# A change to a kernel

A Trainium2 kernel in raw Bass. Each change is traced through the code before it is run; then its result is given, and at the end why.

## The inputs

From the reference program:

~~~python
D_MODEL = 1024
BATCH = 1
SEQ = 256
DEPTH = 2
DEC_BATCH = 8
DEC_SEQ = 8
PAST_LEN = 2048
PAGE_SIZE = 128
N_META = 16
SSD_EXPAND = 2
D_INNER = SSD_EXPAND * D_MODEL
HEAD_DIM = 64
N_HEADS = D_INNER // HEAD_DIM
N_GROUPS = 4
D_STATE = 128
CONV_K = 4
CONV_DIM = D_INNER + 2 * N_GROUPS * D_STATE
CHUNK = 128
POOL_WINDOWS = (2, 4, 8, 16)
N_POOL_GROUPS = 4
POOL_DIM = D_MODEL
POOL_GROUP_DIM = POOL_DIM // N_POOL_GROUPS
MAX_WIN = 16
D_FF = ((8 * D_MODEL // 3 + 127) // 128) * 128
IN_COLS = D_INNER + CONV_DIM + N_HEADS + POOL_DIM + 2 * D_MODEL
EPS = 1e-6
kernel_name = 'hybrid_ssd_pool_macaron_decode_step'
~~~

The reference program's inputs, by name, type and shape:

~~~text
x_prompt: float32 [1, 256, 1024]
x_sample: float32 [8, 8, 1024]
state_ssm: float32 [2, 8, 32, 64, 128]
state_conv: float32 [2, 8, 3, 3072]
state_pool: float32 [2, 8, 15, 1024]
meta_tokens: float32 [16, 1024]
ln_ffn1_pre: float32 [2, 1024]
ln_ffn1_post: float32 [2, 1024]
ffn1_w_in: float32 [2, 1024, 5632]
ffn1_w_out: float32 [2, 2816, 1024]
ln_mix_pre: float32 [2, 1024]
ln_mix_post: float32 [2, 1024]
w_in: float32 [2, 1024, 8224]
conv_w: float32 [2, 4, 3072]
conv_b: float32 [2, 3072]
dt_bias: float32 [2, 32]
a_log: float32 [2, 32]
d_skip: float32 [2, 32]
ssd_norm: float32 [2, 2048]
w_ssd_branch: float32 [2, 2048, 1024]
pool_w: float32 [2, 4, 256, 256]
pool_scale: float32 [2, 1024]
w_pool_branch: float32 [2, 1024, 1024]
w_out: float32 [2, 1024, 1024]
ln_ffn2_pre: float32 [2, 1024]
ln_ffn2_post: float32 [2, 1024]
ffn2_w_in: float32 [2, 1024, 5632]
ffn2_w_out: float32 [2, 2816, 1024]
~~~

## The kernel

This version passes the check below. Parts that the changes do not touch are left out, as marked.

~~~python
from contextlib import ExitStack
import concourse.bass as bass
from concourse import mybir
from concourse.alu_op_type import AluOpType as ALU
ACT = mybir.ActivationFunctionType
F32 = mybir.dt.float32
F32R = mybir.dt.float32r
P = 128
D_MODEL, D_FF, D_INNER, DEPTH = 1024, 2816, 2048, 2
N_HEADS, HEAD_DIM, N_GROUPS, D_STATE = 32, 64, 4, 128
SEQS, STEPS, N_META, SEQ = 8, 8, 16, 256
CONV_K, MAX_WIN = 4, 16
EPS = 1e-6
KD, KF, KI = D_MODEL // P, D_FF // P, D_INNER // P
SAMPLE = SEQS * STEPS
T = SAMPLE + N_META + SEQ
CHUNKS = [(0, SAMPLE + N_META), (SAMPLE + N_META, P), (SAMPLE + N_META + P, P)]
NXBC = KI + 2 * N_GROUPS
HIST = CONV_K - 1
CSTRIDE = STEPS + HIST
CW = SEQS * CSTRIDE + HIST + N_META + SEQ
CP = SEQS * CSTRIDE
PHIST = MAX_WIN - 1
PSTRIDE = STEPS + PHIST
PW = SEQS * PSTRIDE + PHIST + N_META + SEQ
PP = SEQS * PSTRIDE
CKEEP = HIST * (SEQS + 1)
PKEEP = PHIST * (SEQS + 1)
UT = 8
RING = 4
OUT_UNITS = 3
AHEAD = 2
G_F1A, G_F1B, G_MA, G_MB, G_F2A, G_F2B = (KD * i for i in range(6))
G_SSD = 6 * KD
G_D = G_SSD + KI
G_PS = G_D + KI
G_CB = G_PS + KD
G_CW = G_CB + NXBC
G_DTB = G_CW + CONV_K * NXBC
G_AL = G_DTB + N_HEADS
NPAR = G_AL + N_HEADS
C_ID = 0
# ... lines 43 to 46 left out
C_ONE = C_LAT0 + P
C_META = C_ONE + P
C_SEL = C_META + P
C_BLK = C_SEL + N_HEADS
C_CNT = C_BLK + SEQS
NCON = C_CNT + 4 * PHIST
N_G = 2 * (2 * KF + KD) + 1 + 2 * N_GROUPS + 2 * KI + 3 * KD + KD + 2 * KD + KD
N_A = 3 * KD
N_B = 2 * KF + KI + 3 * KD
N_HI = N_A + N_B
N_VAL = 2 * KF + KI + 5 * KD
N_GATE = 2 * KF + KI + 2 * KD
N_SQ = 3 * KD + 3 * KD + KI
N_SUM = 3 * KD
N_XSUM = 3 * (KD - 1)
N_STAT = 7
N_PBT = 2
ST_F1A, ST_F1B, ST_MA, ST_Y, ST_MB, ST_F2A, ST_F2B = range(N_STAT)
V_F1, V_X1, V_Y = KD, KD + KF, 2 * KD + KF
V_U = V_Y + KI
V_MG, V_X2, V_F2 = V_U + KD, V_U + 2 * KD, V_U + 3 * KD
H_F1, H_X1, H_Y = KD, KD + KF, 2 * KD + KF
H_U = H_Y + KI
H_PW, H_MG, H_X2, H_F2 = (H_U + KD * i for i in range(1, 5))
S_F1, S_X1, S_Y = KD, 2 * KD, 3 * KD
S_WO, S_X2, S_F2 = (S_Y + KI + KD * i for i in range(3))
MASKED = -30000.0
PW_UNITS = (2, 1, 1)
PHASES = {
# ... lines 76 to 79 left out
U0, M0 = {}, {}
UNITS = N_M = 0
for _name, (_u, _m) in PHASES.items():
    U0[_name], M0[_name] = UNITS, N_M
    UNITS, N_M = UNITS + _u, N_M + _m
assert N_M == N_G and UNITS % RING == 0 and SEQS == UT
def z_at(t, last):
    return 2 * t + (1 if last else 2)
def slot_of(phase, n):
    return (U0[phase] + n) % RING
TILES_PER_GROUP = KI // N_GROUPS
XS_BANK, Z_BANK = 1, 0
CB_BANK = [(g + 2) % N_GROUPS for g in range(N_GROUPS)]
U_BANK, GATE_BANK, SB_BANK = 1, 2, 3
SO = SEQS * P + P
DK = 3 * N_HEADS
def rep(ap, n, at):
    v = ap.unsqueeze(at)
    shape = list(v.shape)
    shape[at] = n
    return v.broadcast_to(shape)
def seqs(ap, stride):
    return ap.rearrange("p (b s) -> p b s", s=stride)
def build(nc, x_in, wts, par_in, con_in, own_dram, cst_in, pst_in, ssm_in, y_out, ssm_out, conv_out, pool_out):
    with ExitStack() as ctx:
        def sb(name, shape, dt=F32):
            return ctx.enter_context(nc.sbuf_tensor(name, shape, dt))
        def sem(name):
            return ctx.enter_context(nc.semaphore(name))
# ... lines 109 to 121 left out
        bc = sb("bc", [P, 2 * N_GROUPS, T])
# ... lines 123 to 129 left out
        acc = sb("acc", [P, T])
        rpre = sb("rpre", [P, T])
        rpost = sb("rpost", [P, T])
        t_a = sb("t_a", [P, RING, T])
        t_b = sb("t_b", [P, RING, T])
        sq = sb("sq", [P, RING, T])
        xp = sb("xp", [P, CW])
# ... lines 137 to 145 left out
        eab = sb("eab", [P, 2, T])
        class Carve:
            def __init__(self, ap):
                self.ap, self.at = ap, 0
            def take(self, *shape, rows=P):
                n = 1
                for d in shape:
                    n *= d
                v = self.ap[0:rows, self.at:self.at + n]
                self.at += n
                if len(shape) > 1:
                    names = "abc"[:len(shape)]
                    v = v.rearrange(f"p ({' '.join(names)}) -> p {' '.join(names)}", **dict(zip(names, shape)))
                return v
        def flat(t):
            return t[:, :, :].rearrange("p a b -> p (a b)")
        c = Carve(flat(fo))
        cb = c.take(N_GROUPS, T)
        pst = c.take(2, P)
# ... lines 165 to 171 left out
        xs = t_b[:, 2:4, :]
# ... lines 173 to 181 left out
        xdt = c.take(3, P)
# ... lines 183 to 188 left out
        gb = [ctx.enter_context(nc.psum_tensor(f"gb{i}", [P, 512], F32)) for i in range(RING)]
        kb = [ctx.enter_context(nc.psum_tensor(f"kb{i}", [P, 512], F32)) for i in range(4)]
# ... lines 191 to 205 left out
        gate_done = sem("gate_ready")
        val_in = sem("value_ready")
        sum_done = sem("square_of_output_summed")
        sq_done = sem("square_ready")
# ... lines 210 to 214 left out
        cv_in = sem("conv_sum_ready")
# ... lines 216 to 232 left out
        e_exp = sem("decay_per_channel_ready")
        st_dec = sem("states_decayed")
        xt_full = sem("x_transposed")
        xd_done = sem("xdt_ready")
        b_ready = sem("group_b_in_place")
        bm_ready = sem("group_b_apart")
        m_done = sem("masked_cb_ready")
        cs_full = sem("chunk_states_ready")
        p_done = sem("states_chained")
        y_full = sem("y_products_ready")
        y_read = sem("y_products_read")
        su_full = sem("sample_update_ready")
        so_done = sem("new_states_ready")
        so_free = sem("new_states_stored")
        st_landed = sem("states_landed")
        s_ph = sem("pool_history_landed")
# ... lines 249 to 253 left out
        def cc(c, n=P, rows=P):
            return con[0:rows, c:c + n]
        def tri(c):
            return (C_TRI0 if c == 0 else C_TRI1)
# ... lines 258 to 260 left out
            def unit(u, slot):
                sp_.wait_ge(w_rawfree, u + 1)
                sp_.dma_start(wraw[:, slot, :], wts[u, :, :]).then_inc(w_landed[slot], 16)
            def units(L, u0, u1):
                with sp_.Fori(u0 // RING, u1 // RING) as i:
                    for s in range(RING):
                        unit(L * UNITS + RING * i + s, s)
# ... lines 268 to 276 left out
        def _(pool):
            pool.sem_inc(w_rawfree, RING)
            def lo(u, s):
                pool.wait_ge(w_hi, u + 1)
                pool.tensor_tensor(wlo[:, s, :], wraw[:, s, :], whi[:, s, :].bitcast(F32), ALU.subtract).then_inc(w_lo, 1)
                pool.wait_ge(w_lo, u + 1)
                pool.sem_inc(w_rawfree, 1)
            def ahead(L, u):
                lo(L * UNITS + u + AHEAD, (u + AHEAD) % RING)
            def run(L, u0, u1):
                n = (u1 - u0) // RING
                with pool.Fori(0, n) as i:
                    for s in range(RING):
                        lo(L * UNITS + u0 + AHEAD + RING * i + s, (u0 + AHEAD + s) % RING)
                for u in range(u0 + n * RING, u1):
                    ahead(L, u)
            def sum_x(L, u, n, s0):
                ahead(L, u)
                for k in range(1, KD):
                    pool.wait_ge(sq_done, L * N_SQ + s0 + k + 1)
                    if k == 1:
                        pool.tensor_tensor(acc[:, :], sq[:, 0, :], sq[:, 1, :], ALU.add).then_inc(x_sum, 1)
                        ahead(L, u + 1)
                    else:
                        pool.wait_ge(x_sum, L * N_XSUM + n * (KD - 1) + k - 1)
                        pool.tensor_tensor(acc[:, :], acc[:, :], sq[:, k % RING, :], ALU.add).then_inc(x_sum, 1)
            def ssd_step(L, t, q, last):
                u = U0["ssd"] + 2 * t
                if not last:
                    lo(L * UNITS + u + 1 + AHEAD, slot_of("ssd", 2 * q + 1 + AHEAD))
                pool.wait_ge(dec_done, L + 1)
                pool.wait_ge(st_landed, 16 * (L * KI + t) + 16)
                pool.wait_ge(so_free, 16 * (L * KI + t) + 16)
                ds_ = dec[:, 2 * DK:].rearrange("p (b h) -> p b h", b=SEQS)[:, :, bass.ds(2 * t, 2)]
                pool.tensor_tensor(so[:, 0:SEQS * P].rearrange("p (b h d) -> p b h d", b=SEQS, h=2),
                                   st[:, :].rearrange("p (b h d) -> p b h d", b=SEQS, h=2), rep(ds_, HEAD_DIM, 3), ALU.mult).then_inc(st_dec, 1)
                lo(L * UNITS + U0["ssd"] + z_at(t, last) + AHEAD, slot_of("ssd", z_at(q + 2, last) + AHEAD))
            for s in range(AHEAD):
                lo(s, s)
            pool.wait_ge(s_con, 32)
            pool.tensor_copy(maskr[:, :], own_in[:, 0:2 * P])
            pool.tensor_copy(identr[:, :], cc(C_ID))
            pool.tensor_copy(halfr[0:HEAD_DIM, :], own_in[0:HEAD_DIM, 2 * P:4 * P]).then_inc(consts, 1)
            for L in range(DEPTH):
                sum_x(L, 0, 0, 0)
# ... lines 322 to 333 left out
        def _(act):
            act.sem_inc(xbc_done, 1)
            def load_x(half):
                k = slice(KD // 2 * half, KD // 2 * (half + 1))
                act.dma_start(x[:, k, :], x_in[:, k, :]).then_inc(s_x[half], 16)
            load_x(0)
            act.dma_start(par[:, :, :], par_in).then_inc(s_x[0], 16)
            def split(u, slot):
                act.wait_ge(w_free, u + 1)
                act.activation(whi[:, slot, :], wraw[:, slot, :], ACT.Copy).then_inc(w_hi, 1)
            def ahead(L, phase, n, step=0):
                slot = slot_of(phase, n + AHEAD)
                u = L * UNITS + step + (U0[phase] + n + AHEAD)
                at = L * (UNITS // RING * 16) + step * (16 // RING) + (U0[phase] + n + AHEAD - slot) * (16 // RING) + 16
                act.wait_ge(w_landed[slot], at)
                split(u, slot)
            def root(L, n):
                act.wait_ge(stat_full, L * N_STAT + n + 1)
                e = 1 if n in (ST_F1B, ST_F2B) else 0
                scale = (4.0 if e else 1.0) / (D_INNER if n == ST_Y else D_MODEL)
                act.activation(rtok[:, 0, :], kb[1][:, 0:3], ACT.Sqrt, bias=eps[:, e:e + 1], scale=scale).then_inc(sd_done, 1)
            def split_x(L, gain, n, v0, phase):
                ahead(L, phase, 0)
                for k in range(KD):
                    act.wait_ge(val_in, L * N_VAL + v0 + k + 1)
                    act.activation(ahi[:, k, :], x[:, k, :], ACT.Copy, scale=par[:, L, gain + k:gain + k + 1]).then_inc(hi_done, 1)
                    if k >= RING:
                        act.wait_ge(x_sum, L * N_XSUM + n * (KD - 1) + max(1, k - RING))
                    act.activation(sq[:, k % RING, :], x[:, k, :], ACT.Square).then_inc(sq_done, 1)
                    if k == 1:
                        ahead(L, phase, 1)
            def ffn_in(L, ph_, v0):
                m0 = M0[ph_]
                def group(i, first):
# ... lines 368 to 370 left out
                    for q in range(2):
                        if not first:
                            ahead(L, ph_, 2 * q, RING * i)
                        act.wait_ge(g_out, L * N_G + m0 + RING * i + 2 * q + 1 + RING)
                        act.activation(t_b[:, 2 * q, :], t_a[:, 2 * q, :], ACT.Silu).then_inc(gate_done, 1)
                        if not first:
                            ahead(L, ph_, 2 * q + 1, RING * i)
                        act.wait_ge(val_in, L * N_VAL + v0 + 2 * i + q + 1)
                        act.activation(bhi[:, 2 * i + q, :], t_b[:, 2 * q + 1, :], ACT.Copy).then_inc(hi_done, 1)
                group(0, True)
                with act.Fori(1, KF // 2) as i:
                    group(i, False)
            def out_squares(L, ph_, units):
                with act.Fori(0, KD // RING) as i:
                    for j in range(RING):
                        for s in range(units):
                            ahead(L, ph_, units * j + s, RING * units * i)
                        act.wait_ge(g_out, L * N_G + M0[ph_] + RING * i + j + 1 + RING)
                        act.activation(sq[:, j, :], fo[:, RING * i + j, :], ACT.Square).then_inc(sq_done, 1)
            def silu_xbc(L, c, dst, side, bank):
                cv = gb[bank][:, 0:CW - HIST]
                act.wait_ge(cso_done, L * NXBC + c + 1)
                act.dma_start(conv_out[L * NXBC + c, :, :], cso[:, side, :]).then_inc(cso_free[side], 16)
                act.wait_ge(cv_in, L * NXBC + c + 1)
                bias = par[:, L, bass.ds(G_CB + c, 1)]
                act.activation(seqs(dst[:, 0:SAMPLE], STEPS), seqs(cv[:, 0:CP], CSTRIDE)[:, :, 0:STEPS], ACT.Silu, bias=bias)
                act.activation(dst[:, SAMPLE:T], cv[:, CP:CW - HIST], ACT.Silu, bias=bias).then_inc(xbc_done, 1)
            def head_rows(L, t):
                for h in range(2):
                    ins = act.activation(rx[:, h, :], ss[:, :].bitcast(F32), ACT.Copy, scale=con[:, bass.ds(C_SEL + 2 * t + h, 1)])
                ins.then_inc(rx_done, 1)
            def exp_l(L, t, q):
                act.wait_ge(l_full, L * KI + t + 1)
                act.activation(gb[2][:, :], gb[2][:, :], ACT.Exp)
                n0 = CHUNKS[0][1]
                act.activation(eab[:, q, :], gb[3][:, 2 * n0:2 * n0 + T], ACT.Exp).then_inc(e_exp, 1)
                act.activation(gb[3][0:n0, 0:2 * n0], gb[3][0:n0, 0:2 * n0], ACT.Exp).then_inc(l_exp, 1)
            def ssd_step(L, t, q, rows, last):
                if not last:
                    ahead(L, "ssd", 1 + 2 * q, 2 * t - 2 * q)
                    exp_l(L, t + 1, 1 - q)
                    silu_xbc(L, 2 * N_GROUPS + t + 1, xs[:, 1 - q, :], 1 - q, XS_BANK)
                z = z_at(t, last)
                ahead(L, "ssd", z_at(q, last), 2 * t - 2 * q)
                act.wait_ge(g_out, L * N_G + M0["ssd"] + z + 1 + RING)
                zb = gb[Z_BANK][:, 0:T]
                act.activation(zb, zb, ACT.Silu).then_inc(gate_done, 1)
                act.wait_ge(val_in, L * N_VAL + V_Y + t + 1)
                act.activation(bhi[:, t, :], zb, ACT.Copy, scale=par[:, L, bass.ds(G_SSD + t, 1)]).then_inc(hi_done, 1)
                act.activation(sq[:, 0, :], zb, ACT.Square).then_inc(sq_done, 1)
                if not last:
                    act.wait_ge(st_dec, L * KI + t + 1)
                    load_states(L, t + 1)
                if rows:
                    head_rows(L, t + 2)
                act.wait_ge(so_done, L * KI + t + 2)
                act.dma_start(ssm_out[L * KI + t, :, :], so).then_inc(so_free, 16)
            def load_states(L, t):
                act.dma_start(st[:, :], ssm_in[L * KI + t, :, :]).then_inc(st_landed, 16)
            def evict_bt(L, g):
                act.wait_ge(bt_full, L * N_GROUPS + g + 1)
                act.activation(bt[:, g, :, :].rearrange("p c n -> p (c n)"), kb[g % 2][:, 0:3 * P], ACT.Copy).then_inc(bt_free, 1)
            def evict_cb(L, g):
                act.wait_ge(cb_full, L * N_GROUPS + g + 1)
                act.activation(cb[:, g, :], kb[CB_BANK[g]][:, 0:T], ACT.Copy).then_inc(cb_free, 1)
# ... lines 436 to 485 left out
                def gate(m, first):
                    ahead(L, "mix", 0, 4 * m)
                    ahead(L, "mix", 1, 4 * m)
                    if first:
                        root(L, ST_Y)
                    ahead(L, "mix", 2, 4 * m)
                    act.wait_ge(g_out, L * N_G + M0["mix"] + 3 * m + 2 + RING)
                    act.activation(t_b[:, 0, :], t_a[:, 0, :], ACT.Sigmoid).then_inc(gate_done, 1)
                    ahead(L, "mix", 3, 4 * m)
# ... lines 495 to 536 left out
        def _(dve):
# ... lines 538 to 553 left out
            def pcol(L, c):
                return par[:, L, bass.ds(c, 1)]
            def inverse(L, n, dst=None):
                dve.wait_ge(sd_done, L * N_STAT + n + 1)
                dve.reciprocal(rtok[:, 1, :], rtok[:, 0, :]).then_inc(inv_done, 1)
                dve.wait_ge(inv_full, L * N_STAT + n + 1)
                if dst is not None:
                    dve.tensor_copy(dst[:, :], kb[0][:, 0:T])
                    dve.drain()
            def clear_acc():
                dve.memset(acc[:, :], 0.0)
                dve.drain()
            def split_tile(L, k, gain, h0):
                dve.wait_ge(hi_done, L * N_HI + h0 + k + 1)
                dve.scalar_tensor_tensor(alo[:, k, :], x[:, k, :], pcol(L, gain + k), ahi[:, k, :].bitcast(F32),
                                         ALU.mult, ALU.subtract).then_inc(a_done, 1)
            def update_x(L, gain, nxt=None, ahead=0):
                lag = 2
                for s in range(KD + (lag if nxt else 1)):
                    if s < KD:
                        dve.scalar_tensor_tensor(t_a[:, s % RING, :], fo[:, s, :], pcol(L, gain + s), kb[0][:, 0:T], ALU.mult, ALU.mult)
                    if 1 <= s <= KD:
                        dve.tensor_tensor(x[:, s - 1, :], x[:, s - 1, :], t_a[:, (s - 1) % RING, :], ALU.add).then_inc(val_in, 1)
                    if nxt and s >= lag:
                        split_tile(L + ahead, s - lag, *nxt)
                    dve.drain()
            def ffn_in(L, ph_, h0, gt0):
                m0 = M0[ph_]
                with dve.Fori(0, KF // 2) as i:
                    for q in range(2):
                        for part in range(2):
                            r = 2 * q + part
                            dve.wait_ge(g_full, L * N_G + m0 + RING * i + r + 1)
                            dve.tensor_tensor(t_a[:, r, :], gb[r][:, 0:T], rpre[:, :], ALU.mult).then_inc(g_out, 1)
                        dve.drain()
                        dve.wait_ge(gate_done, L * N_GATE + gt0 + 2 * i + q + 1)
                        dve.tensor_tensor(t_b[:, 2 * q + 1, :], t_a[:, 2 * q + 1, :], t_b[:, 2 * q, :], ALU.mult).then_inc(val_in, 1)
                        dve.wait_ge(hi_done, L * N_HI + h0 + 2 * i + q + 1)
                        dve.tensor_tensor(blo[:, 2 * i + q, :], t_b[:, 2 * q + 1, :], bhi[:, 2 * i + q, :].bitcast(F32),
                                          ALU.subtract).then_inc(b_done, 1)
            def out_tiles(L, ph_, s0):
                clear_acc()
                with dve.Fori(0, KD // RING) as i:
                    for j in range(RING):
                        dve.wait_ge(g_full, L * N_G + M0[ph_] + RING * i + j + 1)
                        dve.tensor_copy(fo[:, RING * i + j, :], gb[j][:, 0:T]).then_inc(g_out, 1)
                        dve.wait_ge(sq_done, L * N_SQ + s0 + RING * i + j + 1)
                        dve.tensor_tensor(acc[:, :], acc[:, :], sq[:, j, :], ALU.add).then_inc(sum_done, 1)
                        dve.drain()
            def conv(L, c, m, bank, pair, side):
                dve.wait_ge(g_full, L * N_G + m + 1)
                dve.wait_ge(cso_free[side], L * (NXBC // 2 * 16) + pair * 16 + 16)
                h3 = seqs(xp[:, 0:CP], CSTRIDE)
                raw = gb[bank][:, 0:T]
                last = STEPS - HIST
                dve.tensor_copy(h3[:, :, 0:HIST], seqs(cst[:, c, :], HIST))
                dve.tensor_tensor(seqs(cso[:, side, 0:SEQS * HIST], HIST), seqs(raw[:, 0:SAMPLE], STEPS)[:, :, last:STEPS],
                                  seqs(rpre[:, 0:SAMPLE], STEPS)[:, :, last:STEPS], ALU.mult)
                dve.tensor_tensor(cso[:, side, SEQS * HIST:CKEEP], raw[:, T - HIST:T], rpre[:, T - HIST:T], ALU.mult).then_inc(cso_done, 1)
                dve.tensor_tensor(h3[:, :, HIST:CSTRIDE], seqs(raw[:, 0:SAMPLE], STEPS), seqs(rpre[:, 0:SAMPLE], STEPS), ALU.mult)
                dve.tensor_tensor(xp[:, CP + HIST:CW], raw[:, SAMPLE:T], rpre[:, SAMPLE:T], ALU.mult).then_inc(g_out, 1)
                dve.drain()
                n = CW - HIST
                cv = gb[bank][:, 0:n]
                dve.tensor_scalar(cv, xp[:, 0:n], pcol(L, G_CW + CONV_K * c), None, ALU.mult)
                for k in range(1, CONV_K):
                    dve.drain()
                    ins = dve.scalar_tensor_tensor(cv, xp[:, k:k + n], pcol(L, G_CW + CONV_K * c + k), cv, ALU.mult, ALU.add)
                ins.then_inc(cv_in, 1)
            def group_b(g):
                n0 = CHUNKS[0][1]
                dve.tensor_copy(bcur[SAMPLE:n0, 0, :], bt[SAMPLE:n0, g, 0, :])
                dve.tensor_copy(bcur[:, 1:3, :], bt[:, g, 1:3, :]).then_inc(b_ready, 1)
            def group_b_apart(g):
                dve.tensor_tensor(bm[:, :, :], rep(bt[0:SAMPLE, g, 0, :], SEQS, 1), rep(con[0:SAMPLE, C_BLK:C_BLK + SEQS], P, 2),
                                  ALU.mult).then_inc(bm_ready, 1)
            def heads(ap, at=2):
                return rep(ap, HEAD_DIM, 3)
            def times_l(L, t, g):
                dve.wait_ge(l_exp, L * KI + t + 1)
                n0 = CHUNKS[0][1]
                l4, e4 = (v[:, :].rearrange("p (c h i) -> p c h i", c=2, h=2) for v in (lx, gb[2]))
                dve.tensor_tensor(l4, e4, rep(cb[:, g, n0:T].rearrange("p (c i) -> p c i", c=2), 2, 2), ALU.mult)
                dve.tensor_tensor(lx0[0:n0, :, :], gb[3][0:n0, 0:2 * n0].rearrange("p (h i) -> p h i", h=2),
                                  rep(cb[0:n0, g, 0:n0], 2, 1), ALU.mult).then_inc(m_done, 1)
            def times_dt(L, t):
                dve.wait_ge(xt_full, L * KI + t + 1)
                xt = kb[0][:, 0:3 * P].rearrange("p (c h d) -> p c h d", c=3, h=2)
                v = [b[:, :, :].rearrange("p c (h d) -> p c h d", h=2) for b in (xdt, xdec)]
                dve.tensor_tensor(v[0], xt, heads(dt[:, :, bass.ds(2 * t, 2)]), ALU.mult)
                dve.tensor_tensor(v[1], xt, heads(dtd[:, :, bass.ds(2 * t, 2)]), ALU.mult).then_inc(xd_done, 1)
            def ssd_step(L, t, j, g, g_next, pair, last):
                kt, q = L * KI + t, j % 2
                if not last:
                    conv(L, 2 * N_GROUPS + t + 1, M0["ssd"] + 2 * t + 1, XS_BANK, pair, 1 - q)
                dve.wait_ge(cs_full, kt + 1)
                dve.wait_ge(so_free, 16 * kt + 16)
                dve.tensor_copy(pst[:, 0, :], kb[3][:, 0:P])
                dve.drain()
                for c, dst in ((1, pst[:, 1, :]), (2, so[:, SEQS * P:SO])):
                    for h in range(2):
                        cols = slice(h * HEAD_DIM, (h + 1) * HEAD_DIM)
                        ins = dve.scalar_tensor_tensor(dst[:, cols], pst[:, c - 1, cols], dec[:, bass.ds(DK + c * N_HEADS + 2 * t + h, 1)],
                                                       kb[3][:, c * P + h * HEAD_DIM:c * P + (h + 1) * HEAD_DIM], ALU.mult, ALU.add)
                    if c == 1:
                        dve.drain()
                ins.then_inc(p_done, 1)
                if j == TILES_PER_GROUP - 1 and not last:
                    group_b(g_next)
                if j == 0:
                    group_b_apart(g)
                if not last:
                    times_l(L, t + 1, g_next)
                z = M0["ssd"] + z_at(t, last)
                dve.wait_ge(g_full, L * N_G + z + 1)
                zb, yi = gb[Z_BANK][:, 0:T], kb[1][:, 0:T]
                dve.tensor_tensor(zb, zb, rpre[:, :], ALU.mult).then_inc(g_out, 1)
                dve.wait_ge(e_exp, kt + 1)
                dve.wait_ge(y_full, kt + 1)
                dve.tensor_tensor(yi, yi, eab[:, q, :], ALU.mult)
                dve.drain()
                dve.scalar_tensor_tensor(t_a[:, 0, :], xs[:, q, :], pcol(L, G_D + t), yi, ALU.mult, ALU.add)
                dve.drain()
                dve.tensor_tensor(t_a[:, 1, :], kb[0][:, 0:T], t_a[:, 0, :], ALU.add).then_inc(y_read, 1)
                dve.drain()
                dve.wait_ge(gate_done, L * N_GATE + KF + t + 1)
                dve.tensor_tensor(zb, zb, t_a[:, 1, :], ALU.mult).then_inc(val_in, 1)
                if not last:
                    times_dt(L, t + 1)
                dve.wait_ge(st_dec, kt + 1)
                dve.wait_ge(su_full, kt + 1)
                for b in range(2):
                    cols = slice(b * 4 * P, (b + 1) * 4 * P)
                    ins = dve.tensor_tensor(so[:, cols], so[:, cols], kb[2 + b][:, :], ALU.add)
                ins.then_inc(so_done, 1)
                dve.wait_ge(hi_done, L * N_HI + H_Y + t + 1)
                dve.wait_ge(sq_done, L * N_SQ + S_Y + t + 1)
                dve.tensor_tensor(acc[:, :], acc[:, :], sq[:, 0, :], ALU.add)
                dve.scalar_tensor_tensor(blo[:, t, :], zb, pcol(L, G_SSD + t), bhi[:, t, :].bitcast(F32),
                                         ALU.mult, ALU.subtract).then_inc(b_done, 1)
                dve.drain()
            for L in range(DEPTH):
                if L == 0:
                    for k in range(KD):
# ... lines 698 to 704 left out
                dve.wait_ge(g_full, L * N_G + M0["dt"] + 1)
                dve.tensor_tensor(t_a[:, 0, :], gb[0][:, 0:T], rpre[:, :], ALU.mult).then_inc(g_out, 1)
                dve.drain()
                dve.sem_inc(dt_raw, 1)
                def dt_1():
                    dve.wait_ge(dt_full, L + 1)
                    for c in range(3):
                        cols = slice(c * N_HEADS, (c + 1) * N_HEADS)
                        dve.tensor_tensor(sp[:, 0, cols], kb[1][:, c * P:c * P + N_HEADS], par[:, L, G_DTB:G_DTB + N_HEADS], ALU.add)
                    dve.drain()
                    dve.scalar_tensor_tensor(sp[:, 1, :], sp[:, 0, :], -1.0, sp[:, 0, :], ALU.mult, ALU.max).then_inc(dt_a, 1)
                def dt_2():
                    dve.wait_ge(dt_b, L * N_PBT + 1)
                    dve.tensor_scalar(sp[:, 3, :], sp[:, 2, :], 1.0, None, ALU.add).then_inc(dt_a, 1)
                    dve.drain()
                    dve.tensor_scalar(sp[:, 5, :], sp[:, 3, :], -1.0, 1e-30, ALU.add, ALU.add)
                    dve.drain()
                    dve.reciprocal(sp[:, 1, :], sp[:, 5, :])
                    dve.drain()
# ... lines 724 to 737 left out
                def rows():
                    dve.wait_ge(cum_full, L + 1)
                    cum = kb[2]
                    dve.tensor_copy(ss[0:64, :], cum[0:64, 0:T])
                    dve.tensor_copy(lst[96:128, :], cum[96:128, 0:T])
                    dve.tensor_scalar(lst[64:96, :], cum[64:96, 0:T], -1.0, None, ALU.mult)
                    dve.drain()
                    dve.tensor_tensor(ss[32:64, :], cum[32:64, 0:T], ss[32:64, :].bitcast(F32), ALU.subtract)
                    dve.tensor_tensor(lst[96:128, :], lst[96:128, :].bitcast(F32), cum[96:128, 0:T], ALU.subtract).then_inc(ss_done, 1)
# ... lines 747 to 770 left out
                    ssd_step(L, KI - per + j, j, N_GROUPS - 1, N_GROUPS - 1, (KI - per) // 2 + N_GROUPS + (j + 1) // 2, j == per - 1)
                cnt = con[:, C_CNT:C_CNT + 4 * PHIST].rearrange("p (w c) -> p w c", w=4)
                for i in range(2):
                    dve.memset(up[i][:, PP:PP + PHIST], 0.0)
                dve.drain()
                dve.wait_ge(s_ph, 16 * (L + 1))
                dve.wait_ge(so_free, 16 * (L + 1) * KI + 16)
                for k in range(KD):
                    w = k // 2
                    b = up[k % 2]
                    m = M0["mix"] + 3 * k
                    dve.wait_ge(g_full, L * N_G + m + 1)
                    h3 = seqs(b[:, 0:PP], PSTRIDE)
# ... lines 784 to 791 left out
                    dve.wait_ge(g_full, L * N_G + m + 2)
                    dve.tensor_tensor(t_a[:, 0, :], gb[GATE_BANK][:, 0:T], rpre[:, :], ALU.mult).then_inc(g_out, 1)
                    src, done = b, 0
                    for lvl in range(w + 1):
# ... lines 796 to 805 left out
                    dve.scalar_tensor_tensor(seqs(o[:, 0:SAMPLE], STEPS), seqs(src[:, 0:PP], PSTRIDE)[:, :, PHIST:PSTRIDE], inv,
                                             h3[:, :, PHIST:PSTRIDE], ALU.mult, ALU.subtract)
                    dve.scalar_tensor_tensor(o[:, SAMPLE:T], src[:, p0:PW], inv, b[:, p0:PW], ALU.mult, ALU.subtract).then_inc(val_in, 1)
                    if k == 0:
                        inverse(L, ST_Y, rpost)
                    dve.wait_ge(g_full, L * N_G + m + 3)
                    dve.tensor_tensor(t_a[:, 1, :], gb[SB_BANK][:, 0:T], rpost[:, :], ALU.mult).then_inc(g_out, 1)
                    dve.drain()
                    dve.wait_ge(gate_done, L * N_GATE + KF + KI + k + 1)
                    dve.tensor_tensor(fo[:, k, :], t_a[:, 1, :], t_b[:, 0, :], ALU.mult)
                    dve.drain()
# ... lines 817 to 849 left out
        def _(pe):
            pe.sem_inc(w_free, RING - 1)
            def unit(L, u, slot, bank, hi, lo, k0, first, last, tiles=UT, w0=0, fresh=True, behind=None):
                if fresh:
                    pe.wait_ge(w_lo, L * UNITS + u + 1)
                for j in range(tiles):
                    w = slice((w0 + j) * P, (w0 + j + 1) * P)
                    xh, xl = hi[:, k0 + j, :], lo[:, k0 + j, :]
                    ins = pe.matmul(gb[bank][:, 0:T], whi[:, slot, w], xh, start=first and j == 0, stop=False)
                    if fresh and j == 0:
                        ins.then_inc(w_free, 1)
                    pe.matmul(gb[bank][:, 0:T], whi[:, slot, w], xl, start=False, stop=False)
                    ins = pe.matmul(gb[bank][:, 0:T], wlo[:, slot, w], xh, start=False, stop=last and j == tiles - 1)
                    if last and j == tiles - 1:
                        ins.then_inc(g_full, 1)
                    if behind:
                        behind(j)
            def room(L, m, back=RING):
                pe.wait_ge(g_out, L * N_G + m + 1 + RING - back)
            def from_a(L, u, slot, m, bank):
                room(L, m)
                unit(L, u, slot, bank, ahi, alo, 0, True, True)
            def mean(L, n):
                pe.wait_ge(consts, 2)
                for c, (c0, _) in enumerate(CHUNKS):
                    ins = pe.matmul(kb[1][:, c:c + 1], acc[:, c0:c0 + P], con[:, C_ONE:C_ONE + 1], start=True, stop=True)
                ins.then_inc(stat_full, 1)
            def spread(L, n):
                pe.wait_ge(inv_done, L * N_STAT + n + 1)
                for c, (c0, w) in enumerate(CHUNKS):
                    ins = pe.matmul(kb[0][:, c0:c0 + w], rtok[0:w, 1, c:c + 1].broadcast_to([w, P]), cc(C_ID, w, w), start=True, stop=True)
                ins.then_inc(inv_full, 1)
            def first_units(L, phase, a0, n, stat):
                u, m = U0[phase], M0[phase]
                late = 2
                for k in range(KD + late):
                    if k < KD:
                        pe.wait_ge(a_done, L * N_A + a0 + k + 1)
                    if k == KD - 2:
                        pe.wait_ge(x_sum, L * N_XSUM + (n + 1) * (KD - 1))
                        mean(L, stat)
                    for s in range(RING):
                        j = k - late if s == RING - 1 else k
                        if not 0 <= j < KD:
                            continue
                        if j == 0:
                            pe.wait_ge(w_lo, L * UNITS + u + s + 1)
                            room(L, m + s)
                        w = slice(j * P, (j + 1) * P)
                        ins = pe.matmul(gb[s][:, 0:T], whi[:, s, w], ahi[:, j, :], start=j == 0, stop=False)
                        if (s, j) == (0, 0) or (s in (1, 2) and j == KD - 1) or (s == 3 and j == KD - 1):
                            ins.then_inc(w_free, 1)
                        pe.matmul(gb[s][:, 0:T], whi[:, s, w], alo[:, j, :], start=False, stop=False)
                        ins = pe.matmul(gb[s][:, 0:T], wlo[:, s, w], ahi[:, j, :], start=False, stop=j == KD - 1)
                        if j == KD - 1:
                            ins.then_inc(g_full, 1)
                spread(L, stat)
            def ffn(L, p, a0, b0, n, n_in, n_out):
                first_units(L, p + "i", a0, n, n_in)
                with pe.Fori(1, KF // 2) as i:
                    for s in range(RING):
                        from_a(L, U0[p + "i"] + RING * i + s, s, M0[p + "i"] + RING * i + s, s)
                with pe.Fori(0, KD // RING) as i:
                    for j in range(RING):
                        room(L, M0[p + "o"] + RING * i + j)
                        for s in range(OUT_UNITS):
                            c = OUT_UNITS * j + s
                            pe.wait_ge(b_done, L * N_B + b0 + min(KF, UT * (s + 1)))
                            unit(L, U0[p + "o"] + OUT_UNITS * RING * i + c, c % RING, j, bhi, blo, UT * s, s == 0, s == OUT_UNITS - 1,
                                 min(UT, KF - UT * s))
                pe.wait_ge(sum_done, L * N_SUM + (3 if p == "f2" else 1) * KD)
                mean(L, n_out)
                spread(L, n_out)
            def log_l(L, t):
                n0 = CHUNKS[0][1]
                pe.wait_ge(rx_done, L * KI + t + 1)
                for c in (1, 2):
                    c0, n = CHUNKS[c]
                    dst = gb[2][:, (c - 1) * 2 * P:c * 2 * P]
                    pe.matmul(dst, lst[:, c0:c0 + n], rx[:, :, c0:c0 + n], start=True, stop=False)
                    pe.matmul(dst, identr[:, :], rep(maskr[:, 0:P], 2, 1), start=False, stop=True)
                dst = gb[3][0:n0, 0:2 * n0]
                pe.matmul(dst, lst[:, 0:n0], rx[:, :, 0:n0], start=True, stop=False)
                pe.matmul(dst, identr[0:n0, 0:n0], rep(maskr[0:n0, P:P + n0], 2, 1), start=False, stop=True)
                for h in range(2):
                    ins = pe.matmul(gb[3][:, 2 * n0:2 * n0 + T], halfr[:, h * P:(h + 1) * P], rx[:, h, :], start=h == 0, stop=h == 1)
                ins.then_inc(l_full, 1)
            def x_token_major(L, t, q):
                pe.wait_ge(xbc_done, L * NXBC + 2 * N_GROUPS + t + 2)
                for c, (c0, n) in enumerate(CHUNKS):
                    ins = pe.transpose(kb[0][:, c * P:(c + 1) * P], xs[:, q, c0:c0 + P], cc(C_ID))
                ins.then_inc(xt_full, 1)
            def ssd_step(L, t, q, g, first, last):
                kt = L * KI + t
                n0 = CHUNKS[0][1]
                if not last:
                    pe.wait_ge(g_out, L * N_G + M0["ssd"] + 2 * t + 1 + RING)
                    pe.wait_ge(xbc_done, L * NXBC + 2 * N_GROUPS + t + 2)
                    unit(L, U0["ssd"] + 2 * t + 1, slot_of("ssd", 2 * q + 1), XS_BANK, ahi, alo, 0, True, True)
                pe.wait_ge(xd_done, kt + 1)
                pe.wait_ge(so_done, kt + 1)
                if first:
                    pe.wait_ge(b_ready, L * N_GROUPS + g + 1)
                for c in range(3):
                    ins = pe.matmul(kb[3][:, c * P:(c + 1) * P], bcur[:, c, :], xdec[:, c, :], start=True, stop=True)
                ins.then_inc(cs_full, 1)
                pe.wait_ge(m_done, kt + 1)
                for c, (c0, n) in enumerate(CHUNKS):
                    for h in range(2):
                        ch = slice(h * HEAD_DIM, (h + 1) * HEAD_DIM)
                        rhs = lx0[0:n0, h, :] if c == 0 else lx[:, ((c - 1) * 2 + h) * P:((c - 1) * 2 + h + 1) * P]
                        pe.matmul(kb[0][ch, c0:c0 + n], xdt[0:n, c, ch], rhs, start=True, stop=True)
                if not last:
                    pe.wait_ge(e_exp, kt + 1)
                    log_l(L, t + 1)
                if last:
                    pe.wait_ge(g_out, L * N_G + M0["ssd"] + 2 * t + 1 + RING)
                pe.wait_ge(b_done, L * N_B + KF + t)
                pe.wait_ge(st_landed, 16 * (L * KI + t) + 16)
                cg = N_GROUPS + g
                def from_state(b):
                    c = slice(b * STEPS, (b + 1) * STEPS)
                    pe.matmul(kb[1][:, c], st[:, b * P:(b + 1) * P], bc[:, cg, c], start=True, stop=True)
                unit(L, U0["ssd"] + z_at(t, last), slot_of("ssd", z_at(q + 2, last)), Z_BANK, ahi, alo, 0, True, True, behind=from_state)
                pe.wait_ge(p_done, kt + 1)
                for c in (1, 2):
                    c0, n = CHUNKS[c]
                    ins = pe.matmul(kb[1][:, c0:c0 + n], pst[:, c - 1, :], bc[:, cg, c0:c0 + n], start=True, stop=True)
                ins.then_inc(y_full, 1)
                if first:
                    pe.wait_ge(bm_ready, L * N_GROUPS + g + 1)
                half = SAMPLE // 2
                for b in range(SEQS // 2):
                    for r in range(2):
                        rows = slice(r * half, (r + 1) * half)
                        ins = pe.matmul(kb[2 + r][:, b * P:(b + 1) * P], bm[rows, r * SEQS // 2 + b, :], xdec[rows, 0, :], start=True, stop=True)
                ins.then_inc(su_full, 1)
                if not last:
                    pe.wait_ge(y_read, kt + 1)
                    x_token_major(L, t + 1, 1 - q)
            for L in range(DEPTH):
                ffn(L, "f1", 0, 0, 0, ST_F1A, ST_F1B)
                first_units(L, "dt", KD, 1, ST_MA)
                def from_bc(c):
                    if c >= RING:
                        pe.wait_ge(xbc_done, L * NXBC + c - RING + 2)
                    from_a(L, U0["bc"] + c, slot_of("bc", c), M0["bc"] + c, (1 + c) % RING)
                def b_token_major(g):
                    pe.wait_ge(xbc_done, L * NXBC + g + 2)
                    if g >= 2:
                        pe.wait_ge(bt_free, L * N_GROUPS + g - 1)
                    for c, (c0, n) in enumerate(CHUNKS):
                        ins = pe.transpose(kb[g % 2][:, c * P:(c + 1) * P], bc[:, g, c0:c0 + P], cc(C_ID))
                    ins.then_inc(bt_full, 1)
# ... lines 1004 to 1046 left out
                def mix(k, first):
                    for n, bank in ((0, U_BANK), (1, GATE_BANK)):
                        room(L, M0["mix"] + 3 * k + n, 3)
                        unit(L, U0["mix"] + 4 * k + n, slot_of("mix", n), bank, ahi, alo, 0, True, True)
                    if first:
                        pe.wait_ge(b_done, L * N_B + KF + KI)
                        mean(L, ST_Y)
                    room(L, M0["mix"] + 3 * k + 2, 3)
                    for n in range(2):
                        unit(L, U0["mix"] + 4 * k + 2 + n, slot_of("mix", 2 + n), SB_BANK, bhi, blo, UT * n, n == 0, n == 1)
                        if first and n == 0:
                            spread(L, ST_Y)
                mix(0, True)
# ... lines 1060 to 1079 left out
                        def last_tile(k):
                            if s == 0 and k == KD - 2:
                                pe.wait_ge(b_done, L * N_B + KF + KI + 3 * KD)
# ... lines 1083 to 1088 left out
def kernel(**inputs):
# ... lines 1090 to 1093 left out
    def tiles(w):
        d, k, m = w.shape
        return w.reshape(d, k // P, P, m // P, P).transpose(0, 1, 3, 2, 4)
# ... lines 1097 to 1133 left out
    def cols(v, n):
        return v.reshape(DEPTH, n, P).transpose(2, 0, 1)
    def conv_order(v):
        return np.concatenate([v[..., D_INNER:], v[..., :D_INNER]], axis=-1)
# ... lines 1138 to 1152 left out
    before = ar[:, None] <= ar[None, :]
# ... lines 1154 to 1185 left out
    aps = [nc.dram_tensor(k, v.shape, F32, kind="ExternalInput").ap() for k, v in arrays.items()]
    aps += [nc.dram_tensor(k, s, F32, kind="ExternalOutput").ap() for k, s in outs.items()]
# ... lines 1188 to 1199 left out
~~~

## The check

Each version is built for the chip and then run in the instruction-level simulator with its race detector on. The run must end, and the outputs must be finite and agree with the reference within bounds. A version can fail by a data race, a semaphore race, a deadlock, NaN or inf, wrong values, a read of memory that it has not written, or a refusal by the build. The simulator fills memory that was never written with NaN and refuses most reads of bytes that still belong to an earlier tile.

## Change 1, to the kernel above

~~~diff
--- before.py
+++ after.py
@@ -239,6 +239,8 @@
         m_done = sem("masked_cb_ready")
         cs_full = sem("chunk_states_ready")
         p_done = sem("states_chained")
+        yi_full = sem("intra_products_ready")
+        y_sum = sem("square_of_y_summed")
         y_full = sem("y_products_ready")
         y_read = sem("y_products_read")
         su_full = sem("sample_update_ready")
@@ -311,6 +313,9 @@
                 pool.tensor_tensor(so[:, 0:SEQS * P].rearrange("p (b h d) -> p b h d", b=SEQS, h=2),
                                    st[:, :].rearrange("p (b h d) -> p b h d", b=SEQS, h=2), rep(ds_, HEAD_DIM, 3), ALU.mult).then_inc(st_dec, 1)
                 lo(L * UNITS + U0["ssd"] + z_at(t, last) + AHEAD, slot_of("ssd", z_at(q + 2, last) + AHEAD))
+                pool.wait_ge(sq_done, L * N_SQ + S_Y + t + 1)
+                pool.tensor_tensor(acc[:, :], acc[:, :], sq[:, 0, :], ALU.add).then_inc(y_sum, 1)
+                pool.wait_ge(y_sum, L * KI + t + 1)
             for s in range(AHEAD):
                 lo(s, s)
             pool.wait_ge(s_con, 32)
@@ -417,6 +422,7 @@
                 act.activation(zb, zb, ACT.Silu).then_inc(gate_done, 1)
                 act.wait_ge(val_in, L * N_VAL + V_Y + t + 1)
                 act.activation(bhi[:, t, :], zb, ACT.Copy, scale=par[:, L, bass.ds(G_SSD + t, 1)]).then_inc(hi_done, 1)
+                act.wait_ge(y_sum, L * KI + t)
                 act.activation(sq[:, 0, :], zb, ACT.Square).then_inc(sq_done, 1)
                 if not last:
                     act.wait_ge(st_dec, L * KI + t + 1)
@@ -600,7 +606,7 @@
                         dve.wait_ge(sq_done, L * N_SQ + s0 + RING * i + j + 1)
                         dve.tensor_tensor(acc[:, :], acc[:, :], sq[:, j, :], ALU.add).then_inc(sum_done, 1)
                         dve.drain()
-            def conv(L, c, m, bank, pair, side):
+            def conv_entry(L, c, m, bank, pair, side):
                 dve.wait_ge(g_full, L * N_G + m + 1)
                 dve.wait_ge(cso_free[side], L * (NXBC // 2 * 16) + pair * 16 + 16)
                 h3 = seqs(xp[:, 0:CP], CSTRIDE)
@@ -613,13 +619,22 @@
                 dve.tensor_tensor(h3[:, :, HIST:CSTRIDE], seqs(raw[:, 0:SAMPLE], STEPS), seqs(rpre[:, 0:SAMPLE], STEPS), ALU.mult)
                 dve.tensor_tensor(xp[:, CP + HIST:CW], raw[:, SAMPLE:T], rpre[:, SAMPLE:T], ALU.mult).then_inc(g_out, 1)
                 dve.drain()
+            def tap(L, c, bank, k):
                 n = CW - HIST
                 cv = gb[bank][:, 0:n]
-                dve.tensor_scalar(cv, xp[:, 0:n], pcol(L, G_CW + CONV_K * c), None, ALU.mult)
-                for k in range(1, CONV_K):
-                    dve.drain()
-                    ins = dve.scalar_tensor_tensor(cv, xp[:, k:k + n], pcol(L, G_CW + CONV_K * c + k), cv, ALU.mult, ALU.add)
-                ins.then_inc(cv_in, 1)
+                w = pcol(L, G_CW + CONV_K * c + k)
+                if k == 0:
+                    dve.tensor_scalar(cv, xp[:, 0:n], w, None, ALU.mult)
+                elif k < CONV_K - 1:
+                    dve.scalar_tensor_tensor(cv, xp[:, k:k + n], w, cv, ALU.mult, ALU.add)
+                else:
+                    dve.scalar_tensor_tensor(cv, xp[:, k:k + n], w, cv, ALU.mult, ALU.add).then_inc(cv_in, 1)
+            def conv(L, c, m, bank, pair, side):
+                conv_entry(L, c, m, bank, pair, side)
+                for k in range(CONV_K):
+                    tap(L, c, bank, k)
+                    if k < CONV_K - 1:
+                        dve.drain()
             def group_b(g):
                 n0 = CHUNKS[0][1]
                 dve.tensor_copy(bcur[SAMPLE:n0, 0, :], bt[SAMPLE:n0, g, 0, :])
@@ -644,13 +659,17 @@
                 dve.tensor_tensor(v[1], xt, heads(dtd[:, :, bass.ds(2 * t, 2)]), ALU.mult).then_inc(xd_done, 1)
             def ssd_step(L, t, j, g, g_next, pair, last):
                 kt, q = L * KI + t, j % 2
+                nxt = 2 * N_GROUPS + t + 1
                 if not last:
-                    conv(L, 2 * N_GROUPS + t + 1, M0["ssd"] + 2 * t + 1, XS_BANK, pair, 1 - q)
+                    conv_entry(L, nxt, M0["ssd"] + 2 * t + 1, XS_BANK, pair, 1 - q)
+                    tap(L, nxt, XS_BANK, 0)
                 dve.wait_ge(cs_full, kt + 1)
                 dve.wait_ge(so_free, 16 * kt + 16)
                 dve.tensor_copy(pst[:, 0, :], kb[3][:, 0:P])
                 dve.drain()
                 for c, dst in ((1, pst[:, 1, :]), (2, so[:, SEQS * P:SO])):
+                    if not last:
+                        tap(L, nxt, XS_BANK, c)
                     for h in range(2):
                         cols = slice(h * HEAD_DIM, (h + 1) * HEAD_DIM)
                         ins = dve.scalar_tensor_tensor(dst[:, cols], pst[:, c - 1, cols], dec[:, bass.ds(DK + c * N_HEADS + 2 * t + h, 1)],
@@ -658,6 +677,11 @@
                     if c == 1:
                         dve.drain()
                 ins.then_inc(p_done, 1)
+                dve.wait_ge(yi_full, kt + 1)
+                dve.scalar_tensor_tensor(t_a[:, 0, :], xs[:, q, :], pcol(L, G_D + t), kb[0][:, 0:T], ALU.mult, ALU.add).then_inc(y_read, 1)
+                dve.drain()
+                if not last:
+                    tap(L, nxt, XS_BANK, CONV_K - 1)
                 if j == TILES_PER_GROUP - 1 and not last:
                     group_b(g_next)
                 if j == 0:
@@ -668,27 +692,24 @@
                 dve.wait_ge(g_full, L * N_G + z + 1)
                 zb, yi = gb[Z_BANK][:, 0:T], kb[1][:, 0:T]
                 dve.tensor_tensor(zb, zb, rpre[:, :], ALU.mult).then_inc(g_out, 1)
-                dve.wait_ge(e_exp, kt + 1)
-                dve.wait_ge(y_full, kt + 1)
-                dve.tensor_tensor(yi, yi, eab[:, q, :], ALU.mult)
-                dve.drain()
-                dve.scalar_tensor_tensor(t_a[:, 0, :], xs[:, q, :], pcol(L, G_D + t), yi, ALU.mult, ALU.add)
-                dve.drain()
-                dve.tensor_tensor(t_a[:, 1, :], kb[0][:, 0:T], t_a[:, 0, :], ALU.add).then_inc(y_read, 1)
-                dve.drain()
-                dve.wait_ge(gate_done, L * N_GATE + KF + t + 1)
-                dve.tensor_tensor(zb, zb, t_a[:, 1, :], ALU.mult).then_inc(val_in, 1)
-                if not last:
-                    times_dt(L, t + 1)
                 dve.wait_ge(st_dec, kt + 1)
                 dve.wait_ge(su_full, kt + 1)
                 for b in range(2):
                     cols = slice(b * 4 * P, (b + 1) * 4 * P)
                     ins = dve.tensor_tensor(so[:, cols], so[:, cols], kb[2 + b][:, :], ALU.add)
                 ins.then_inc(so_done, 1)
+                dve.wait_ge(e_exp, kt + 1)
+                dve.wait_ge(y_full, kt + 1)
+                dve.tensor_tensor(yi, yi, eab[:, q, :], ALU.mult)
+                dve.drain()
+                dve.tensor_tensor(t_a[:, 1, :], yi, t_a[:, 0, :], ALU.add)
+                dve.drain()
+                dve.wait_ge(gate_done, L * N_GATE + KF + t + 1)
+                dve.tensor_tensor(zb, zb, t_a[:, 1, :], ALU.mult).then_inc(val_in, 1)
+                if not last:
+                    times_dt(L, t + 1)
                 dve.wait_ge(hi_done, L * N_HI + H_Y + t + 1)
                 dve.wait_ge(sq_done, L * N_SQ + S_Y + t + 1)
-                dve.tensor_tensor(acc[:, :], acc[:, :], sq[:, 0, :], ALU.add)
                 dve.scalar_tensor_tensor(blo[:, t, :], zb, pcol(L, G_SSD + t), bhi[:, t, :].bitcast(F32),
                                          ALU.mult, ALU.subtract).then_inc(b_done, 1)
                 dve.drain()
@@ -774,6 +795,7 @@
                     dve.memset(up[i][:, PP:PP + PHIST], 0.0)
                 dve.drain()
                 dve.wait_ge(s_ph, 16 * (L + 1))
+                dve.wait_ge(y_sum, (L + 1) * KI)
                 dve.wait_ge(so_free, 16 * (L + 1) * KI + 16)
                 for k in range(KD):
                     w = k // 2
@@ -958,7 +980,8 @@
                     for h in range(2):
                         ch = slice(h * HEAD_DIM, (h + 1) * HEAD_DIM)
                         rhs = lx0[0:n0, h, :] if c == 0 else lx[:, ((c - 1) * 2 + h) * P:((c - 1) * 2 + h + 1) * P]
-                        pe.matmul(kb[0][ch, c0:c0 + n], xdt[0:n, c, ch], rhs, start=True, stop=True)
+                        ins = pe.matmul(kb[0][ch, c0:c0 + n], xdt[0:n, c, ch], rhs, start=True, stop=True)
+                ins.then_inc(yi_full, 1)
                 if not last:
                     pe.wait_ge(e_exp, kt + 1)
                     log_l(L, t + 1)
@@ -972,10 +995,6 @@
                     pe.matmul(kb[1][:, c], st[:, b * P:(b + 1) * P], bc[:, cg, c], start=True, stop=True)
                 unit(L, U0["ssd"] + z_at(t, last), slot_of("ssd", z_at(q + 2, last)), Z_BANK, ahi, alo, 0, True, True, behind=from_state)
                 pe.wait_ge(p_done, kt + 1)
-                for c in (1, 2):
-                    c0, n = CHUNKS[c]
-                    ins = pe.matmul(kb[1][:, c0:c0 + n], pst[:, c - 1, :], bc[:, cg, c0:c0 + n], start=True, stop=True)
-                ins.then_inc(y_full, 1)
                 if first:
                     pe.wait_ge(bm_ready, L * N_GROUPS + g + 1)
                 half = SAMPLE // 2
@@ -987,6 +1006,10 @@
                 if not last:
                     pe.wait_ge(y_read, kt + 1)
                     x_token_major(L, t + 1, 1 - q)
+                for c in (1, 2):
+                    c0, n = CHUNKS[c]
+                    ins = pe.matmul(kb[1][:, c0:c0 + n], pst[:, c - 1, :], bc[:, cg, c0:c0 + n], start=True, stop=True)
+                ins.then_inc(y_full, 1)
             for L in range(DEPTH):
                 ffn(L, "f1", 0, 0, 0, ST_F1A, ST_F1B)
                 first_units(L, "dt", KD, 1, ST_MA)
@@ -1050,6 +1073,7 @@
                         unit(L, U0["mix"] + 4 * k + n, slot_of("mix", n), bank, ahi, alo, 0, True, True)
                     if first:
                         pe.wait_ge(b_done, L * N_B + KF + KI)
+                        pe.wait_ge(y_sum, (L + 1) * KI)
                         mean(L, ST_Y)
                     room(L, M0["mix"] + 3 * k + 2, 3)
                     for n in range(2):
~~~

### Trace

1. The hunks, in diff order.
 - Two semaphores, `yi_full` and `y_sum`.
 - Pool `ssd_step`: adds `sq[:, 0, :]` into `acc`, increments `y_sum`, then waits on it.
 - Act `ssd_step`: waits `y_sum` before the Square into `sq[:, 0, :]`.
 - DVE `conv` is split into `conv_entry` and `tap(k)` on `xp` and gb[1].
 - DVE `ssd_step`: taps are interleaved with the `pst` chain. `t_a[:, 0]` is now formed from kb[0] after `yi_full`, with `y_read` on it. The `so` add moves before the `yi` work, and the `acc` add goes.
 - DVE waits `y_sum` before the mix loop.
 - PE: `yi_full` on the last intra matmul; the two `pst` matmuls into kb[1] move after `x_token_major`; `y_sum` is awaited before `mean(L, ST_Y)`.

2. Does every `y_sum` wait have a reachable count? Only Pool increments it, once per step, 16 per layer.
 - Act at t=0, L=0 waits 0; at t=7 it waits 7, meaning adds 0 to 6 are done; at t=15, L=1 it waits 31.
 - PE and DVE wait 16 and 32 after the layer.
 - Add t-1 needs `sq_done` for t-1, which Act gave one step earlier. The counts fit.

3. Can the new Pool wait on `sq_done` starve the weight pipeline?
 - In step t Pool makes units 2t+3 and 2t+4 before the wait. PE in step t uses 2t+1 and 2t+2, made in Pool step t-1 before that step's wait.
 - Act's `ahead` calls in step t need raw slots freed by units 2t-1 and 2t, both already subtracted.
 - Act waits `st_dec` after its Square, and Pool gives `st_dec` before its `sq_done` wait.
 - At t=15 Pool makes unit 33, and `mix` at k=0 uses 32 and 33 before PE stops for `y_sum`. Add 15 needs only Act's Square. No cycle here.

4. Is `acc` ordered across engines?
 - The clearing lines before the ssd loop are left out. The former DVE accumulation needed them ahead of step 0 on DVE.
 - Step 0's `val_in` follows on DVE, then Act's Square, then `sq_done`, then Pool's add.
 - Between Pool adds, `pool.wait_ge(y_sum, L * KI + t + 1)` waits on completion, which answers the Trainium skill's GPSIMD page warning that program order is no barrier between Q7 cores.
 - `mean` reads `acc` after `y_sum` reaches (L+1)*KI. Both Pool operands are SBUF, so the engine may read them.

5. Is `sq[:, 0, :]` overwritten while Pool reads it? In the loop Act's new wait stops that. Later squares, in the output projection, follow `g_out` from DVE, which waited `y_sum` before the mix loop. Ordered on both sides.

6. The taps accumulate in place in gb[1]; is each same-engine read after write drained?
 - `conv_entry` ends in a drain, then tap 0.
 - The `pst[:, 0, :]` copy and a drain precede tap 1.
 - After the c=1 writes, `if c == 1: dve.drain()` precedes tap 2.
 - The `t_a[:, 0]` operation and its drain precede tap 3, which increments `cv_in`.
 - The c=1 operation reads `pst[:, 0]` after a drain, and c=2 reads `pst[:, 1]` after another. All four taps, k=0, 1, 2 and 3, are issued once.

7. Does any other engine touch gb[1] in the longer tap window?
 - PE, after the XS unit, writes kb[3], kb[0], gb[2], gb[3], gb[0], kb[1] and kb[2].
 - Act exponentiates gb[2] and gb[3]; its gb[1] access waits `cv_in`.
 - The next XS unit waits `xbc_done` of that silu. No bank conflict arises.

8. `cv_in` now depends on `cs_full`, `so_free` and `yi_full`. Does PE need `cv_in` to reach them?
 - In step t PE waits `xbc_done` at 2*N_GROUPS+t+2. With the initial increment that is tile t, not t+1.
 - Then come `xd_done`, `so_done` and `m_done` at kt+1, given in the previous step or the preamble, and the intra matmuls increment `yi_full`.
 - `so_free` comes from the store of step t-1. None depends on tap 3.

9. PE now puts the y matmuls after `x_token_major(t+1)`; is there a loop through DVE?
 - PE waits `y_read`, given right after `yi_full`, and `xbc_done` of tile t+1, given by Act after `cv_in`.
 - Act reaches that silu after `exp_l(t+1)`, which needs PE's `log_l`, issued earlier.
 - DVE reaches `y_full` after `st_dec` and `su_full`; PE's su matmuls need only `p_done` and `bm_ready`, both earlier on DVE.
 - At t=15 there is no transpose, and `y_full` follows su directly.

10. kb[0]: the DVE read of the intra products waits `yi_full`, carried by the last of six matmuls. The tensor engine page states that matmuls start and complete in program order, so all six have landed. The columns 0:80, 80:208 and 208:336 cover `T`. The transposes of t+1 overwrite the bank only after `y_read`, on that reader, and no later DVE line in step t reads the old products. `times_dt` waits `xt_full`.

11. kb[1]: `from_state` in step t waits `b_done` KF+t, after the previous step's reads. The y matmuls write 80:336, and DVE multiplies after `y_full`. Columns 64:80 have no printed PE writer in the step in either order; their setup is outside the printed lines, and the change leaves their treatment the same. `pst` is rewritten only after DVE has waited `y_full`.

12. Moved lifetimes.
 - `xs[:, q, :]` was already ordered to DVE through `xt_full` in the previous step, and its next writer needs a later `cv_in`.
 - `t_a[:, 0]` survives untouched until `t_a[:, 1]`.
 - `eab[:, q, :]` is rewritten through `l_full` of t+2, behind `xd_done` of t+1, issued after the `yi` multiply.
 - `xdec` is rewritten by `times_dt` after `su_full`.
 - `so` is stored after `so_done`, which follows the `p_done` writes too.
 - PE's next kb[3] writes wait `so_done`.

13. Operands: each changed DVE operation has at most one PSUM tensor input (such as kb[0], `cv` or `yi`), within the PSUM page's limit of one. The sum `xs*D + intra + inter*decay` is only reassociated.

14. Forecast: a pass. The riskiest new access is the early overwrite of kb[0] by the t+1 transposes. It is closed by `.then_inc(y_read, 1)` on the only remaining reader and `pe.wait_ge(y_read, kt + 1)`. What doubt remains concerns lines not printed, around the clearing of `acc` and kb[1].

Verdict before the run: it passes the check (chance of passing: 88 in 100).

### Result

The version passed the check. It also gave the right result on a Trainium2 chip.

## Why change 1 passed

A near version failed with a data race:

~~~text
RaceCondition: Single-core race (core 0)
WRITE(sq) without proper synchronization with prior op READ(sq) which is Pool instruction #165, but this WRITE is only synchronized with Pool instructions through #164.
Prior Instruction I-578 :  PL TensorTensor wait:S[square_ready]>=40 out=[dt.float32@acc_set:[[336, 128], [1, 336]]] in=[dt.float32@acc_set:[[336, 128], [1, 336]], dt.float32@sq_set:[[1344, 128], [1, 336]]] op=AluOpType.add  update:S[square_of_y_summed]++1
Current Instruction I-5169 : DVE TensorTensor out=[dt.float32@sq_set+1:[[1344, 128], [1, 470]]] in=[dt.float32@tail0_49_set+961:[[2016, 128], [1, 470]], dt.float32@tail0_49_set+960:[[2016, 128], [1, 470]]] op=AluOpType.add 
~~~

From that version to this one:

~~~diff
--- before.py
+++ after.py
@@ -796,4 +796,5 @@
                 dve.drain()
                 dve.wait_ge(s_ph, 16 * (L + 1))
+                dve.wait_ge(y_sum, (L + 1) * KI)
                 dve.wait_ge(so_free, 16 * (L + 1) * KI + 16)
                 for k in range(KD):
~~~

In this version Pool, not DVE, adds `sq[:, 0, :]` into `acc`. The place where that could most easily break is the end of the step loop, where the memory of `sq` is used again at once.

The near version's message shows the reuse. Pool TensorTensor I-578 reads `sq` after square_ready>=40, and S_Y + 15 + 1 = 24 + 16 = 40, so it is the add of t=15 in layer 0. The conflicting access is DVE I-5169, an add of neighbouring columns that writes 470 elements from `sq` offset 1. PW is 471, so this is likely the first window level of the mix loop, whose lines are left out. Elements 1 to 470 cover most of `sq[:, 0, :]`, elements 0 to 335.

DVE was synchronised with Pool only through #164, while the read is #165. The two versions differ by `dve.wait_ge(y_sum, (L + 1) * KI)`. In layer 0 it waits for 16, which Pool gives only when add 15 completes.

In the kernel before the change DVE made the add itself and ended the step with `dve.drain()`, so reader and later writer shared one engine. The deciding rule comes from the message: a write must be ordered after another engine's read.

The trace in hindsight. The forecast was right. Step 5 decided it: it asked whether `sq[:, 0, :]` is overwritten under Pool's read and cited the DVE wait before the mix loop. It considered only Act's squares as later writers. It did not find the DVE scratch write over `sq` that the message shows, whose line is left out, so the right line was cited for a smaller reason. Step 14 ranked the kb[0] overwrite as riskiest; its closing by `y_read` holds, but the near version broke at `sq`.



The pass settles for the simulator, and the correct chip result supports, the doubts left open in steps 4 and 11 over the unprinted clearing of `acc` and the setup of kb[1] columns 64:80; both rested on left-out lines.

To carry over. When a read moves from one engine to another, look for every later writer of that memory, scratch views under other names included, and check that each waits on the new reader's completion where a drain on the shared engine used to suffice.
